# A change to a kernel

A Trainium2 kernel in raw Bass. Each change is traced through the code before it is run; then its result is given, and at the end why.

## The inputs

From the reference program:

~~~python
D_MODEL = 1024
BATCH = 1
SEQ = 256
DEPTH = 2
DEC_BATCH = 1
DEC_SEQ = 64
PAST_LEN = 256
CHUNK = 64
EPS = 1e-6
F32 = jnp.float32
D_RNN = 512
RNN_BLOCKS = 8
RNN_BLOCK = D_RNN // RNN_BLOCKS
CONV_W = 4
LRU_C = 8.0
D_POOL = 512
POOL_WINDOWS = (2, 4, 8, 16)
POOL_GROUPS = 4
POOL_GROUP = D_POOL // POOL_GROUPS
POOL_HIST = 15
N_HEADS = 8
HEAD_DIM = 64
ROT_DIM = HEAD_DIM // 4
ROPE_THETA = 500000.0
D_ATT = N_HEADS * 2 * HEAD_DIM
Q_BLOCK = 128
N_BRANCH = 3
IN_COLS = 2 * D_RNN + D_POOL + 3 * D_ATT + N_BRANCH * D_MODEL
PEER_HEADS = 8
D_KEY = 256
N_KEYS = 128
N_EXPERTS = N_KEYS * N_KEYS
PEER_TOPK = 16
PEER_BLOCK = 256
kernel_name = 'hybrid_rglru_pool_diffattn_peer_stream_step'
~~~

The reference program's inputs, by name, type and shape:

~~~text
x_prompt: float32 [1, 256, 1024]
x_sample: float32 [1, 64, 1024]
cache_k: float32 [2, 1, 256, 8, 2, 64]
cache_v: float32 [2, 1, 256, 8, 128]
state_conv: float32 [2, 1, 3, 512]
state_lru: float32 [2, 1, 512]
state_pool: float32 [2, 1, 15, 512]
norm1_g: float32 [2, 1024]
w_in: float32 [2, 1024, 7680]
conv_w: float32 [2, 4, 512]
conv_b: float32 [2, 512]
lru_wa: float32 [2, 8, 64, 64]
lru_ba: float32 [2, 512]
lru_wx: float32 [2, 8, 64, 64]
lru_bx: float32 [2, 512]
lru_L: float32 [2, 512]
pool_w: float32 [2, 4, 128, 128]
pool_scale: float32 [2, 512]
lam_q1: float32 [2, 64]
lam_k1: float32 [2, 64]
lam_q2: float32 [2, 64]
lam_k2: float32 [2, 64]
subln_g: float32 [2, 128]
proj_a: float32 [2, 512, 1024]
proj_b: float32 [2, 512, 1024]
proj_c: float32 [2, 1024, 1024]
w_out: float32 [2, 1024, 1024]
norm2_g: float32 [2, 1024]
peer_wq: float32 [2, 1024, 2048]
peer_subkeys: float32 [2, 2, 128, 128]
peer_u: float32 [2, 16384, 1024]
peer_v: float32 [2, 16384, 1024]
final_g: float32 [1024]
~~~

## The kernel

This version passes the check below. Parts that the changes do not touch are left out, as marked.

~~~python
from contextlib import ExitStack
import numpy as np
import concourse.bass as bass
from concourse import mybir
F32 = mybir.dt.float32
U32 = mybir.dt.uint32
ALU = mybir.AluOpType
ACT = mybir.ActivationFunctionType
AX_X = mybir.AxisListType.X
P = 128
DEPTH, D_MODEL, SEQ, DEC_SEQ, PAST = 2, 1024, 256, 64, 256
TOK = SEQ + DEC_SEQ
TILES = 3
TOKD = TILES * P
KC = D_MODEL // P
D_RNN = D_POOL = 512
RC = D_RNN // P
CONV_W, POOL_HIST, CHUNK = 4, 15, 64
HEADS, HD = 8, 64
# ... lines 20 to 24 left out
PH, NK, TOPK = 8, 128, 16
# ... lines 26 to 37 left out
ROW = dict(conv_state=0, pool_state=3, lru_state=18, conv_w=19, conv_b=23, lru_ba=24, lru_bx=25,
           lru_L=26, pool_scale=27)
NROW = 28
ST_CP, ST_PP, ST_CS, ST_PS, ST_LP, ST_LS = 0, 3, 18, 21, 36, 37
UNIT = 256
SLOTS = 5
# ... lines 44 to 50 stand in the diff
    + [x for h in range(PH - 2) for x in ((2, h), (1, h + 2))] + [(2, PH - 2), (2, PH - 1)]
UNITS = len(ORDER)
STEPS = [(n, g) for n, (t, _) in enumerate(ORDER) for g in range(PICKS_T[t] // GROUP)]
GROUPS = len(STEPS)
# ... lines 55 to 90 stand in the diff
    with ctx:
        def sb(name, shape, dt=F32):
            return ctx.enter_context(nc.sbuf_tensor(name, shape, dt))
        started = []
        def signal(name, per_layer, unit=1, start=0):
            s = Signal(ctx.enter_context(nc.semaphore(name)), per_layer, unit, start)
            if start:
                started.append(s)
            return s
        def landing(name, per_layer):
            return signal(name, per_layer, 16)
        def parts(name, size):
# ... lines 103 to 115 left out
            return cut
        X = sb("X", [P, TILES, D_MODEL])
# ... lines 118 to 130 stand in the diff
        SALL0 = cut(2 * PH, NK, at=0)
        HN0 = cut(D_MODEL)
# ... lines 133 to 135 left out
        CAND2 = cut(TOPK, TOPK)
        UVX = cut(ROW_UV)
# ... lines 138 to 145 stand in the diff
        RG = cut(RC, XC_W)
        IG = cut(RC, XC_W)
# ... lines 148 to 159 left out
        MT0 = cut(KC, P)
# ... lines 161 to 167 left out
        rows = cut(D_RNN, at=10672)
# ... lines 169 to 199 left out
        DG = GC[:, D_MODEL:D_MODEL + N_DG * CHUNK].rearrange("p (n c) -> p n c", n=N_DG)
# ... lines 201 to 216 left out
        IDX = sb("IDX", [P, 2, TOPK], U32)
# ... lines 218 to 226 left out
        def bank(i, a=0, b=512):
            return ps[:, i * 512 + a:i * 512 + b]
        setup = signal("setup", 0)
# ... lines 230 to 236 stand in the diff
        qkv_used = [signal(f"qkv_used{i}", HEADS // 2, start=1) for i in range(2)]
        cache_in = [landing(f"cache_in{i}", 2 * HEADS // 2) for i in range(2)]
        layer_done = signal("layer_done", 4, start=1)
# ... lines 240 to 249 left out
        nt_ev = signal("nt_ev", 2 * TILES * TURNS)
# ... lines 251 to 292 left out
        ga_ps = signal("ga_ps", GB * N_BRANCH)
# ... lines 294 to 304 stand in the diff
        mb_ev = signal("mb_ev", CHUNKS)
        mt_ready = signal("mt_ready", 1)
        xb_ps = signal("xb_ps", GB)
        xb_ev = signal("xb_ev", GB)
        x_done = signal("x_done", 2)
        wq012_in = [landing(f"wq012_in{i}", 1) for i in range(AHEAD)]
        wqh_in = landing("wqh_in", 2 * (PH - AHEAD))
        wqh_used = signal("wqh_used", 2 * (PH - AHEAD))
        pq_ps = signal("pq_ps", Q_BLOCKS)
        pq_ev = signal("pq_ev", Q_BLOCKS)
        sc_ps = signal("sc_ps", Q_BLOCKS)
        sc_ev = signal("sc_ev", Q_BLOCKS)
# ... lines 317 to 324 stand in the diff
        dg_ready = signal("dg_ready", PICKS)
        shifted = signal("shifted", 2)
# ... lines 327 to 334 stand in the diff
            def row(name, n=1):
                return rows[ROW[name]:ROW[name] + n, :]
            def diag(t, half):
                a = half * HD
                return t[a:a + HD, :, a:a + HD]
            def blocks(w, half):
                return w[l].rearrange("(c two) i j -> two i c j", two=2)[half]
# ... lines 342 to 365 left out
        small_in = landing("small_in", NSMALL)
        block = ctx.enter_context(nc.Block())
        @block.sync
        def _(sp):
            for t in range(2):
# ... lines 371 to 376 stand in the diff
                at = 0
                for k, src in enumerate(srcs):
                    c = src.shape[0] // P
                    i = sp.dma_start(W[:, slot, at:at + c, :], src.rearrange("(c p) n -> p c n", p=P))
                    at += c
                    i.then_inc(w_in_slot[slot].sem, 16)
            with sp.Fori(0, DEPTH) as l:
                def ff_unit(u):
# ... lines 385 to 399 stand in the diff
                with sp.Fori(0, HEADS // 2) as g:
                    for par in range(2):
                        h = g * 2 + par
                        sp.wait_ge(*qkv_used[par].at(l, g))
                        for part in range(3):
                            col = COL_Q + part * HEADS * HW + h * HW
                            sp.dma_start(
                                WQKV[par][:, :, part * HW:(part + 1) * HW],
                                w_in[l, :, bass.ds(col, HW)].rearrange("(c p) n -> p c n", p=P))\
# ... lines 409 to 411 left out
                            .then_inc(cache_in[par].sem, 16)
# ... lines 413 to 419 stand in the diff
                    sp.dma_start(two(W[:, slot].rearrange("p c n -> p (c n)")), src.rearrange("k p m -> p k m"))\
                        .then_inc(w_in_slot[slot].sem, 16)
                def half(i, src):
                    return sp.dma_start(WH[i].rearrange("p c n -> p (c n)"), src)
                for u in range(GB):
                    for b in range(5):
                        blocks(b, FF_USES[b] + u, merge_w[l, b, 2 * u:2 * u + 2])
                sp.wait_ge(*yt_ps.at(l, HEADS))
# ... lines 428 to 449 stand in the diff
                    half(5, query_w[l, 2 * AHEAD + n]).then_inc(wqh_in.sem, 16)
                def rest_out(u):
                    if u < 2:
                        for i in range(2 * u, 2 * u + 2):
# ... lines 454 to 476 stand in the diff
            sp.dma_start(y_sample[0], HN[2][0:DEC_SEQ, :]).then_inc(stored.sem, 16)
            sp.wait_ge(stored.sem, 3 * 16)
        @block.gpsimd
        def _(pool):
# ... lines 481 to 484 left out
            pool.memset(rows[:, :], 0.0).then_inc(setup.sem, 1)
# ... lines 486 to 501 left out
            pool.dma_start(PINV[:, :, :], pool_inv.partition_broadcast(P)).then_inc(loaded_t.sem, 16)
# ... lines 503 to 527 left out
            table = peer_uv.rearrange("l e d -> (l e) d")
            def gathers(l, n):
                t, first = ORDER[n][0], GROUP * STEPS.index((n, 0))
# ... lines 531 to 543 stand in the diff
                        rotary(l, g, par)
# ... lines 545 to 553 left out
                pool.drain().then_inc(layer_done.sem, 1)
                pool.wait_ge(*layer_done.at(l, 4))
        @block.tensor
        def _(pe):
            pe.wait_ge(setup.sem, 13)
            def norm_turn(l, n, tiles):
                for t in tiles:
                    pe.wait_ge(*hn_ready.at(l, n * TILES + t + 1))
                    for a in range(TURNS):
                        done = (n * TILES + t) * TURNS + a
                        if done >= 2:
                            pe.wait_ge(*nt_ev.at(l, done - 1))
                        for c in range(KC // TURNS):
                            i = pe.transpose(bank(TURN_BANK[n][t] + a, c * P, (c + 1) * P),
                                             HN[t][:, (a * KC // TURNS + c) * P:(a * KC // TURNS + c + 1) * P],
                                             ident[:, :])
                        i.then_inc(nt_ps.sem, 1)
            def qkv(l, h, par, tiles):
                for t in tiles:
# ... lines 573 to 584 left out
                    if t == TILES - 1:
                        pe.drain().then_inc(qkv_used[par].sem, 1)
            def gate(l, u, b):
                pe.wait_ge(*sga_ev.at(l, u * N_BRANCH + (b + 1 - N_BRANCH)))
                pe.wait_ge(*w_in_slot[b].at(l, FF_USES[b] + u + 1))
# ... lines 590 to 593 left out
                pe.drain().then_inc(w_used[b].sem, 1)
            def branches(l, u):
                pe.wait_ge(*m0_ev.at(l, u))
                pe.wait_ge(*w_in_slot[3].at(l, FF_USES[3] + u + 1))
# ... lines 598 to 601 left out
                pe.drain().then_inc(w_used[3].sem, 1)
                pe.wait_ge(*w_in_slot[4].at(l, FF_USES[4] + u + 1))
# ... lines 604 to 607 left out
                pe.drain().then_inc(w_used[4].sem, 1)
            def merged_turn(l, u):
# ... lines 610 to 614 left out
                                     ident[:, :])
# ... lines 616 to 651 stand in the diff
                    pe.wait_ge(*xb_ev.at(l, 1))
                pe.wait_ge(*w_in_slot[u % 2].at(l, BEFORE_REST[u % 2] + u // 2 + 1))
                for t in range(2):
                    for c in range(KC):
                        i = pe.matmul(two(bank(4 + u % 3, t * UNIT, (t + 1) * UNIT)), MT[:, c, t * P:(t + 1) * P],
                                      W2[u % 2][:, :, c, :], start=c == 0, stop=c == KC - 1)
                i.then_inc(xb_ps.sem, 1)
                pe.drain().then_inc(w_used[u % 2].sem, 1)
            def first_queries(l, h, k):
                if k == 0 and h >= 1:
                    pe.wait_ge(*sc_ev.at(l, h))
                if h >= AHEAD:
                    pe.wait_ge(*wqh_in.at(l, 2 * (h - AHEAD) + k + 1))
# ... lines 665 to 670 left out
                if k == 1:
                    i.then_inc(pq_ps.sem, 1)
                if h >= AHEAD:
                    pe.drain().then_inc(wqh_used.sem, 1)
# ... lines 675 to 679 left out
            def rest_queries(l, h):
                slot = h % 2
                pe.wait_ge(*sc_ev.at(l, PH + h - 1))
                pe.wait_ge(*w_in_slot[slot].at(l, BEFORE_Q[slot] + h // 2 + 1))
# ... lines 684 to 687 left out
                i.then_inc(pq_ps.sem, 1)
                pe.drain().then_inc(w_used[slot].sem, 1)
            def rest_scores(l, h):
                pe.wait_ge(*pq_ev.at(l, PH + h + 1))
# ... lines 692 to 696 left out
            def head(l, g, par, nxt):
# ... lines 698 to 751 left out
                pe.drain().then_inc(cache_free.sem, 1)
            def experts(l, s):
                t = ORDER[STEPS[s][0]][0]
                acc = ACC[t]
# ... lines 756 to 762 stand in the diff
                                for half in range(2):
                                    r = slice(half * CHUNK, (half + 1) * CHUNK)
                                    o = ((half + swap) % 2) * CHUNK
                                    n = (acc + 2 * half + d) * 512
# ... lines 767 to 774 stand in the diff
                    for k in range(2):
# ... lines 776 to 778 left out
                        for c in range(KC):
# ... lines 780 to 782 left out
                    pe.drain().then_inc(w_used[FF_SLOT[u]].sem, 1)
# ... lines 784 to 836 left out
                for u in range(GB):
                    branches(l, u)
                    if u + 1 < GB:
                        for b in range(N_BRANCH):
                            gate(l, u + 1, b)
# ... lines 842 to 858 stand in the diff
                    first_queries(l, 0, k)
# ... lines 860 to 866 stand in the diff
                    first_queries(l, 2, k)
                chunk(l, 2)
                first_scores(l, 2)
                for s in range(GROUPS):
# ... lines 871 to 876 left out
                    h = AHEAD + s // 4
                    if h < PH:
                        if s % 4 < 2:
                            first_queries(l, h, s % 4)
                        if s % 4 == 2:
# ... lines 882 to 888 stand in the diff
                        if at == 0:
                            if h == 0:
                                pe.wait_ge(*nt_ev.at(l, 2 * TILES * TURNS))
# ... lines 892 to 897 stand in the diff
        def _(act):
            act.wait_ge(setup.sem, 13)
            act.wait_ge(loaded_x.sem, 4 * 16)
            def squares(tiles):
                for t in tiles:
                    act.activation(HN[t], X[:, t, :], ACT.Square, accum_out=ss[:, t:t + 1])
                    act.drain()
                    act.activation(sd[:, t:t + 1], ss[:, t:t + 1], ACT.Sqrt, bias=eps_c[:, :], scale=1.0 / D_MODEL)\
                        .then_inc(sq_done.sem, 1)
            def turned(l, n, tiles):
                for t in tiles:
                    for a in range(TURNS):
                        act.wait_ge(*nt_ps.at(l, (n * TILES + t) * TURNS + a + 1))
                        act.activation(HT[:, a * KC // TURNS:(a + 1) * KC // TURNS, t * P:(t + 1) * P],
                                       bank(TURN_BANK[n][t] + a).rearrange("p (c k) -> p c k", k=P), ACT.Copy)\
                            .then_inc(nt_ev.sem, 1)
# ... lines 914 to 946 left out
            def weights(l, s):
                act.wait_ge(*av_ready.at(l, s + 1))
                act.activation(GV[:, :], AV[:, :], ACT.Gelu).then_inc(gv_ready.sem, 1)
# ... lines 950 to 962 stand in the diff
                        n, c = 2 * u + k, 2 * j + k
                        act.wait_ge(*ff_ps.at(l, n + 1))
                        src = bank(4 + n % 2, 0, TOK)
# ... lines 966 to 972 left out
                        act.drain().then_inc(ff_ev.sem, 1)
# ... lines 974 to 978 left out
                act.drain()
# ... lines 980 to 990 left out
                act.drain()
                for c in range(RC):
                    act.activation(DEC[:, c, :], RG[:, c, :], ACT.Exp, scale=nsp[:, c:c + 1])
                act.drain()
                for c in range(RC):
                    act.activation(RG[:, c, :], RG[:, c, :], ACT.Tanh, scale=nsp[:, c:c + 1])
                act.drain().then_inc(decay.sem, 1)
# ... lines 998 to 1014 left out
                def gates(u):
                    if u >= 2:
                        act.wait_ge(*m0_ev.at(l, u - 1))
                    for b in range(N_BRANCH):
                        act.wait_ge(*ga_ps.at(l, u * N_BRANCH + b + 1))
                        act.activation(SGA[:, u % 2, b, :], bank(b, 0, UNIT), ACT.Sigmoid).then_inc(sga_ev.sem, 1)
# ... lines 1021 to 1031 left out
                def chunk(c):
                    act.wait_ge(*cb_ps.at(l, c + 1))
                    if c >= 2:
                        act.wait_ge(*mb_ev.at(l, c - c % 2))
                    if c % 2 == 0:
                        act.activation(SG[:, 0:2, :], two(bank(4, 0, 2 * REST)), ACT.Sigmoid).then_inc(sb_ev.sem, 1)
                    else:
                        act.activation(SG[:, 2, :], bank(5, 0, REST), ACT.Sigmoid).then_inc(sb_ev.sem, 1)
                def first_queries(h):
                    act.wait_ge(*pq_ps.at(l, h + 1))
                    act.activation(QS[:, :, 0:P], two(bank(7, 0, 2 * P)), ACT.Copy).then_inc(pq_ev.sem, 1)
# ... lines 1043 to 1046 left out
                def rest_queries(h):
                    act.wait_ge(*pq_ps.at(l, PH + h + 1))
                    act.activation(QS[:, :, 0:UNIT], two(bank(4 + 2 * (h % 2))), ACT.Copy).then_inc(pq_ev.sem, 1)
                def rest_scores(h):
                    act.wait_ge(*sc_ps.at(l, PH + h + 1))
# ... lines 1052 to 1054 left out
                def shift(t):
                    act.wait_ge(*uv_free.at(l, DONE_T[t]))
# ... lines 1057 to 1061 left out
                act.wait_ge(*xa_ev.at(l, GB))
# ... lines 1063 to 1074 left out
                for s in range(GROUPS):
                    weights(l, s)
                    if s + AHEAD - 1 < CHUNKS:
                        chunk(s + AHEAD - 1)
                    h = AHEAD + s // 4
                    if h < PH:
                        if s % 4 == 2:
# ... lines 1082 to 1091 stand in the diff
                        rest_queries(h)
                    if 0 <= h < PH and at == 1:
# ... lines 1094 to 1100 left out
                    if s == BEGIN_T[1] + 1:
                        act.wait_ge(*x_done.at(l, 1))
                        squares([0])
                    if s * GROUP == DONE_T[1]:
                        shift(1)
# ... lines 1106 to 1111 stand in the diff
        @block.vector
        def _(dve):
            dve.wait_ge(setup.sem, 13)
            dve.wait_ge(loaded_x.sem, 4 * 16)
            def fence():
                dve.drain()
            def normed(l, n, t):
                dve.wait_ge(*sq_done.at(l, n * TILES + t + 1))
                dve.reciprocal(rstd[:, t:t + 1], sd[:, t:t + 1])
                fence()
                dve.wait_ge(*gain_in.at(l, n + 1))
                dve.scalar_tensor_tensor(out=HN[t], in0=X[:, t, :], scalar=rstd[:, t:t + 1],
                                         in1=G, op0=ALU.mult, op1=ALU.mult).then_inc(hn_ready.sem, 1)
            def head(l, g, par):
# ... lines 1126 to 1130 left out
                dve.drain().then_inc(kt_ev.sem, 1)
# ... lines 1132 to 1146 left out
                for t in range(TILES):
# ... lines 1148 to 1156 left out
                    dve.drain().then_inc(p_ready.sem, 1)
# ... lines 1158 to 1205 left out
            def indices(t, half):
# ... lines 1207 to 1232 left out
                dve.drain().then_inc(idx_ready.sem, 1)
            def gates(l, unit, half):
                dve.wait_ge(*gex_ready.at(l, unit + 1))
                dve.reciprocal(GRC[:, :], GSM[:, half:half + 1])
                fence()
                dve.tensor_scalar(GATE[:, :], GEX[:, half, :], GRC[:, :], None, ALU.mult)
                fence()
# ... lines 1240 to 1247 stand in the diff
                dve.wait_ge(*gv_ready.at(l, s + 1))
                a = g * GROUP
# ... lines 1250 to 1255 left out
                dve.drain().then_inc(wv_ready.sem, 1)
            def route(l, n, parts):
                t, h = ORDER[n]
                for part in parts:
                    if part == 0:
                        dve.wait_ge(*sc_ev.at(l, (PH if t else 0) + h + 1))
                        best_keys(t, h)
                    elif part == 1:
                        candidates()
                    elif part == 2:
                        best_pairs(l, n)
# ... lines 1267 to 1273 stand in the diff
                    dve.tensor_tensor(SG[:, 0:2, :], SG[:, 0:2, :], two(bank(6, 0, 2 * REST)), ALU.mult)
                    fence()
                    dve.tensor_tensor(SG[:, 0, :], SG[:, 0, :], SG[:, 1, :], ALU.add).then_inc(mb_ev.sem, 1)
                    fence()
                else:
                    dve.tensor_tensor(SG[:, 2, :], SG[:, 2, :], bank(5, REST, 2 * REST), ALU.mult)
                    fence()
                    dve.tensor_tensor(MT[:, dc, 0:REST], SG[:, 0, :], SG[:, 2, :], ALU.add).then_inc(mb_ev.sem, 1)
                    if c + 1 == CHUNKS:
                        fence()
                        dve.tensor_copy(MT[:, :, REST:2 * P], MT[:, :, P:REST]).then_inc(mt_ready.sem, 1)
            def rest_output(l, u):
                dve.wait_ge(*xb_ps.at(l, u + 1))
                x = X[:, 1:3, u * UNIT:(u + 1) * UNIT]
                dve.tensor_tensor(x, x, two(bank(4 + u % 3)), ALU.add).then_inc(xb_ev.sem, 1)
            def clear(t):
                dve.memset(ps[:, ACC[t] * 512:(ACC[t] + 4) * 512], 0.0).then_inc(acc_clear.sem, 1)
            def add_experts(l, t):
                dve.wait_ge(*uv_free.at(l, DONE_T[t]))
# ... lines 1293 to 1300 left out
                else:
# ... lines 1302 to 1310 stand in the diff
                    dve.tensor_tensor_reduce(LAMV[:, 2 * a, :], LAMV[:, 2 * a, :], LAMV[:, 2 * a + 1, :], 1.0, 0.0,
                                             ALU.mult, ALU.add, LD[:, a:a + 1])
                dve.tensor_tensor(SUBG[:, :], SUBG[:, :], LCON[:, 1:2], ALU.mult)
                dve.drain().then_inc(lam_dot.sem, 1)
# ... lines 1315 to 1326 left out
                dve.drain().then_inc(sp_in.sem, 1)
# ... lines 1328 to 1335 left out
                dve.wait_ge(*nt_ev.at(l, TILES * TURNS))
# ... lines 1337 to 1356 left out
                dve.drain().then_inc(xc_ready.sem, 1)
# ... lines 1358 to 1376 left out
                dve.drain().then_inc(d_ready.sem, 1)
# ... lines 1378 to 1384 left out
                dve.drain().then_inc(oma.sem, 1)
# ... lines 1386 to 1406 left out
                dve.drain().then_inc(so_ready.sem, 1)
# ... lines 1408 to 1416 left out
                dve.drain().then_inc(sso_ready.sem, 1)
# ... lines 1418 to 1423 left out
                dve.drain().then_inc(on_ready.sem, 1)
                for u in range(GB):
# ... lines 1426 to 1434 left out
                    dve.tensor_tensor(M0[:, u * UNIT:(u + 1) * UNIT], sg[0], sg[2], ALU.add).then_inc(m0_ev.sem, 1)
                for n in range(GB):
                    dve.wait_ge(*xa_ps.at(l, n + 1))
                    x = X[:, 0, n * UNIT:(n + 1) * UNIT]
# ... lines 1439 to 1446 stand in the diff
                    n, g = STEPS[s]
                    t = ORDER[n][0]
                    if g == 0:
                        gates(l, n, n % 2)
# ... lines 1451 to 1461 stand in the diff
                        clear(1)
                    if s == BEGIN_T[2] - 2:
                        dve.wait_ge(*sc_ev.at(l, Q_BLOCKS))
                        dve.nop(nofuse=True)
                        clear(2)
                    if s * GROUP == DONE_T[1] + GROUP:
                        add_experts(l, 1)
# ... lines 1469 to 1487 stand in the diff
def constants():
    pos = np.concatenate([np.arange(SEQ), PAST + np.arange(DEC_SEQ), PAST + np.arange(DEC_SEQ)])
# ... lines 1490 to 1494 left out
    pool_inv = (1.0 / counts).astype(np.float32)
# ... lines 1496 to 1498 left out
def kernel(**inputs):
# ... lines 1500 to 1505 left out
    rows = {"peer_uv": _np.concatenate([inputs["peer_u"], inputs["peer_v"]], axis=-1)}
    def blocks(w):
        l, d, m = w.shape
# ... lines 1509 to 1514 stand in the diff
    for name, a in [(n, inputs[n]) for n in _INS] + list(constants().items()) + list(rows.items()):
        a = _np.ascontiguousarray(a)
        arrays[f"in_{name}_dram"] = a
        args.append(nc.dram_tensor(f"in_{name}_dram", a.shape, _mybir.dt.from_np(a.dtype), kind="ExternalInput").ap())
    for i, shape in enumerate(_OUTS):
        args.append(nc.dram_tensor(f"out_{i}_dram", shape, _mybir.dt.float32, kind="ExternalOutput").ap())
# ... lines 1521 to 1523 left out
~~~

## The check

Each version is built for the chip and then run in the instruction-level simulator with its race detector on. The run must end, and the outputs must be finite and agree with the reference within bounds. A version can fail by a data race, a semaphore race, a deadlock, NaN or inf, wrong values, a read of memory that it has not written, or a refusal by the build. The simulator fills memory that was never written with NaN and refuses most reads of bytes that still belong to an earlier tile.

## Change 1, to the kernel above

~~~diff
--- before.py
+++ after.py
@@ -44,7 +44,6 @@
 HB = D_RNN // UNIT
 GB = D_MODEL // UNIT
 GROUP = 4
-RING = 10
 ROW_UV = 2 * D_MODEL
 PICKS_T = (TOPK, TOPK, TOPK // 2)
 ORDER = [(0, h) for h in range(PH)] + [(1, 0), (1, 1)]\
@@ -55,36 +54,47 @@
 PICKS = GROUPS * GROUP
 DONE_T = [GROUP * (1 + max(s for s, (n, _) in enumerate(STEPS) if ORDER[n][0] == t)) for t in range(TILES)]
 BEGIN_T = [min(s for s, (n, _) in enumerate(STEPS) if ORDER[n][0] == t) for t in range(TILES)]
-RING_USES = [(PICKS - r + RING - 1) // RING for r in range(RING)]
+JOIN = [0] * 10 + [84, 160]
+SLOT_OF, PREV, NTH = [], [], []
+for _p in range(PICKS):
+    _last = [max([q for q in range(_p) if SLOT_OF[q] == r], default=r - len(JOIN)) if JOIN[r] <= _p else PICKS
+             for r in range(len(JOIN))]
+    _r = _last.index(min(_last))
+    PREV.append(max(_last[_r], -1))
+    NTH.append(SLOT_OF.count(_r))
+    SLOT_OF.append(_r)
+RING_USES = [SLOT_OF.count(r) for r in range(len(JOIN))]
 N_DG = 8
 ACC = (0, 0, 4)
 FF_UNITS = ((0, 0), (0, 1), (2, 0), (2, 1), (1, 0), (1, 1))
-FF_SLOT = (2, 0, 1, 3, 4, 2)
+FF_SLOT = (0, 2, 3, 4, 1, 0)
 FF_NTH = (0, 0, 0, 0, 0, 1)
-FF_USES = [1, 1, 2, 1, 1]
-BEFORE_OUT = [FF_USES[i] + GB for i in range(SLOTS)]
-BEFORE_REST = [BEFORE_OUT[i] + (i < GB) for i in range(SLOTS)]
+FF_USES = [2, 1, 1, 1, 1]
+BEFORE_REST = [FF_USES[i] + GB for i in range(SLOTS)]
 BEFORE_Q = [BEFORE_REST[i] + 2 for i in range(2)]
 SLOT_USES = [BEFORE_Q[i] + PH // 2 for i in range(2)] + BEFORE_REST[2:]
 CHUNKS = 2 * KC
+KEPT = 2
+BLOCK_OF = [KC - KEPT + i if i < KEPT else i - KEPT for i in range(KC)]
 REST = TOK - P
 CHUNK_W = ((0, 1, 3), (2, 4))
 AHEAD = 3
 OUT_STEP = CHUNKS - 2
-Q_STEP = OUT_STEP + GB + 3
+TURN_STEP = OUT_STEP + GB + 2
+Q_STEP = TURN_STEP + 2
 Q_BLOCKS = 2 * PH
 TURNS = 2
-TURN_BANK = ((2, 2, 2), (4, 4, 6))
+TURN_BANK = ((2, 2, 2), (2, 4, 6))
 class Signal:
     def __init__(self, sem, per_layer, unit=1, start=0):
         self.sem, self.per_layer, self.unit, self.start = sem, per_layer, unit, start
     def at(self, l, n):
         return self.sem, (l * self.per_layer + n) * self.unit + self.start
 def build(nc, x_prompt, x_sample, cache_k, cache_v, state_conv, state_lru, state_pool,
-          norm1_g, w_in, conv_w, conv_b, lru_wa, lru_ba, lru_wx, lru_bx, lru_L,
+          w_in, conv_w, conv_b, lru_wa, lru_ba, lru_wx, lru_bx, lru_L,
           pool_w, pool_scale, lam_q1, lam_k1, lam_q2, lam_k2, subln_g,
-          norm2_g, peer_subkeys,
-          final_g, rot_table, pool_inv, layer_consts, peer_uv, merge_w, out_w, query_w,
+          peer_subkeys,
+          rot_table, pool_inv, layer_consts, peer_uv, gains, merge_w, out_w, query_w,
           y_prompt, y_sample, k_prompt, v_prompt, conv_prompt, lru_prompt, pool_prompt,
           k_sample, v_sample, conv_sample, lru_sample, pool_sample):
     ctx = ExitStack()
@@ -118,13 +128,15 @@
         HT = sb("HT", [P, KC, TOKD])
         GC = sb("GC", [P, ROW_UV])
         G = GC[:, 0:D_MODEL]
+        def two(a):
+            return a.rearrange("p (k n) -> p k n", k=2)
         cut = parts("YT_SALL", 16 * TOK)
         YT = cut(16, TOK)
         SALL12 = cut(2, 2 * PH, NK, at=0)
         SHIFT = cut(D_MODEL)
         W = sb("W", [P, SLOTS, KC, UNIT])
         W2 = [W[:, i].rearrange("p c n -> p (c n)").rearrange("p (k c n) -> p k c n", k=2, c=KC) for i in range(SLOTS)]
-        WH = [W2[i // 2][:, i % 2] for i in range(6)]
+        WH = [W2[i][:, k] for i in (0, 1, 3) for k in range(2)]
         cut = parts("WQKV_E", 2 * KC * 3 * HW)
         WQKV = cut(2, KC * 3 * HW)
         WQKV = [WQKV[:, i, :].rearrange("p (c n) -> p c n", c=KC) for i in range(2)]
@@ -138,8 +150,9 @@
         cut = parts("MIX_RINGS", 8 * ROW_UV)
         MIX = cut(8, ROW_UV)
         HN = [HN0, MIX[:, 0, 0:D_MODEL], MIX[:, 0, D_MODEL:ROW_UV]]
-        UV = [MIX[:, i, :] for i in range(1, 5)] + [W[:, i].rearrange("p c n -> p (c n)") for i in (3, 4)]\
-            + [UVX] + [MIX[:, i, :] for i in (5, 6, 7)]
+        WF = [W[:, i].rearrange("p c n -> p (c n)") for i in range(SLOTS)]
+        UV = [MIX[:, i, :] for i in range(1, 5)] + [UVX] + [MIX[:, i, :] for i in (5, 6, 7)] + [WF[i] for i in (2, 4, 3, 1)]
+        OUTW = [two(x).rearrange("p k (c n) -> p k c n", c=KC) for x in (MIX[:, 1, :], MIX[:, 2, :], UVX, MIX[:, 0, :])]
         WQ012 = [MIX[:, i, :].rearrange("p (k c n) -> p k c n", k=2, c=KC) for i in (5, 6, 7)]
         XA = cut(RC, XA_W, at=0)
         XC = cut(RC, XC_W)
@@ -230,7 +243,7 @@
         loaded_x = landing("loaded_x", 0)
         loaded_t = landing("loaded_t", 0)
         gain_in = landing("gain_in", 2)
-        gain_used = signal("gain_used", 1)
+        gain_used = signal("gain_used", 2)
         w_in_slot = [landing(f"w_in_slot{i}", SLOT_USES[i]) for i in range(SLOTS)]
         w_used = [signal(f"w_used{i}", SLOT_USES[i], start=1) for i in range(SLOTS)]
         qkv_in = [landing(f"qkv_in{i}", 3 * HEADS // 2) for i in range(2)]
@@ -294,11 +307,12 @@
         sga_ev = signal("sga_ev", GB * N_BRANCH, start=N_BRANCH)
         pa_ps = signal("pa_ps", GB)
         m0_ev = signal("m0_ev", GB, start=1)
+        outw_in = [landing(f"outw_in{i}", 1) for i in range(GB)]
         mta_ps = signal("mta_ps", GB)
         mta_ev = signal("mta_ev", GB)
         xa_ps = signal("xa_ps", GB)
         xa_ev = signal("xa_ev", GB)
-        half_in = [landing(f"half_in{i}", KC) for i in range(5)]
+        half_in = [landing(f"half_in{i}", KC - KEPT) for i in range(5)]
         half_used = [signal(f"half_used{i}", KC) for i in range(5)]
         cb_ps = signal("cb_ps", CHUNKS)
         sb_ev = signal("sb_ev", CHUNKS)
@@ -317,8 +331,8 @@
         best_ready = signal("best_ready", UNITS)
         gex_ready = signal("gex_ready", UNITS)
         idx_ready = signal("idx_ready", UNITS)
-        uv_in = [landing(f"uv_in{i}", RING_USES[i]) for i in range(RING)]
-        uv_free = signal("uv_free", PICKS, start=RING)
+        uv_in = [landing(f"uv_in{i}", RING_USES[i]) for i in range(len(JOIN))]
+        uv_free = signal("uv_free", PICKS)
         av_ready = signal("av_ready", GROUPS)
         gv_ready = signal("gv_ready", GROUPS)
         wv_ready = signal("wv_ready", GROUPS)
@@ -327,8 +341,6 @@
         acc_clear = signal("acc_clear", TILES)
         y_ready = signal("y_ready", 0)
         stored = landing("stored", 0)
-        def two(a):
-            return a.rearrange("p (k n) -> p k n", k=2)
         def bcast(row):
             return row.partition_broadcast(P)
         def small_loads(l):
@@ -371,6 +383,7 @@
                 sp.dma_start(X[:, t, :], x_prompt[0, t * P:(t + 1) * P, :]).then_inc(loaded_x.sem, 16)
             sp.dma_start(X[0:CHUNK, 2, :], x_sample[0]).then_inc(loaded_x.sem, 16)
             sp.dma_start(X[CHUNK:P, 2, :], x_sample[0]).then_inc(loaded_x.sem, 16)
+            sp.dma_start(G, bcast(gains[0])).then_inc(gain_in.sem, 16)
             sp.wait_ge(setup.sem, 8)
             def unit(l, slot, n, srcs):
                 sp.wait_ge(*w_used[slot].at(l, n))
@@ -385,15 +398,14 @@
                     kind, j = FF_UNITS[u]
                     unit(l, FF_SLOT[u], FF_NTH[u],
                          [w_in[l, :, kind * D_RNN + j * UNIT:kind * D_RNN + (j + 1) * UNIT]])
-                for u in range(3):
-                    ff_unit(u)
+                ff_unit(0)
                 sp.wait_ge(*layer_done.at(l, 0))
-                sp.dma_start(G, bcast(norm1_g[l])).then_inc(gain_in.sem, 16)
+                sp.nop(nofuse=True)
                 loads = small_loads(l)
                 assert len(loads) == NSMALL
                 for dst, src in loads:
                     sp.dma_start(dst, src).then_inc(small_in.sem, 16)
-                for u in range(3, 3 * HB):
+                for u in range(1, 3 * HB):
                     ff_unit(u)
                 sp.wait_ge(*nt_ev.at(l, TILES * TURNS))
                 sp.nop(nofuse=True)
@@ -413,7 +425,9 @@
                         sp.dma_start(CV[par], cache_v[l, 0, :, h].rearrange("(t p) e -> p t e", p=P))\
                             .then_inc(cache_in[par].sem, 16)
                 sp.wait_ge(*gain_used.at(l, 1))
-                sp.dma_start(G, bcast(norm2_g[l])).then_inc(gain_in.sem, 16)
+                sp.nop(nofuse=True)
+                sp.dma_start(G, gains[bass.ds(l * 2 + 1, 1)].rearrange("a d -> (a d)").partition_broadcast(P))\
+                    .then_inc(gain_in.sem, 16)
                 def blocks(slot, n, src):
                     sp.wait_ge(*w_used[slot].at(l, n))
                     sp.nop(nofuse=True)
@@ -428,22 +442,24 @@
                 sp.nop(nofuse=True)
                 sp.wait_ge(*kv_stored.at(l, HEADS))
                 sp.nop(nofuse=True)
+                for u in range(GB):
+                    sp.dma_start(OUTW[u].rearrange("p k c n -> p k (c n)"),
+                                 out_w[l, 2 * u:2 * u + 2].rearrange("k p m -> p k m")).then_inc(outw_in[u].sem, 16)
                 for h in range(AHEAD):
                     sp.dma_start(WQ012[h].rearrange("p k c n -> p k (c n)"),
                                  query_w[l, 2 * h:2 * h + 2].rearrange("k p m -> p k m")).then_inc(wq012_in[h].sem, 16)
-                for u in range(GB):
-                    blocks(u, BEFORE_OUT[u], out_w[l, 2 * u:2 * u + 2])
                 def chunk_weights(c):
+                    dc = c // 2
                     for i in CHUNK_W[c % 2]:
-                        if c < 2:
-                            sp.wait_ge(*w_used[i // 2].at(l, BEFORE_REST[i // 2]))
+                        if dc == KEPT:
+                            sp.wait_ge(*half_used[(0, 0, 1, 1, 3)[i]].at(l, 1 + (0, 1, 0, 1, 0)[i]))
                         else:
-                            sp.wait_ge(*half_used[i].at(l, c // 2))
+                            sp.wait_ge(*half_used[i].at(l, dc))
                         sp.nop(nofuse=True)
-                        half(i, merge_w[l, i, c // 2]).then_inc(half_in[i].sem, 16)
+                        half(i, merge_w[l, i, BLOCK_OF[dc]]).then_inc(half_in[i].sem, 16)
                 def query_half(n):
                     if n == 0:
-                        sp.wait_ge(*w_used[2].at(l, BEFORE_REST[2]))
+                        sp.wait_ge(*half_used[3].at(l, KEPT))
                     else:
                         sp.wait_ge(*wqh_used.at(l, n))
                     sp.nop(nofuse=True)
@@ -454,23 +470,19 @@
                             sp.wait_ge(*half_used[i].at(l, KC))
                             sp.nop(nofuse=True)
                     blocks(u % 2, BEFORE_REST[u % 2] + u // 2, out_w[l, 2 * u:2 * u + 2])
-                for c in range(AHEAD):
-                    chunk_weights(c)
                 for s in range(4 * (PH - AHEAD)):
-                    if s + AHEAD < CHUNKS:
-                        chunk_weights(s + AHEAD)
                     if s % 4 < 2:
                         query_half(s // 4 * 2 + s % 4)
+                    if 2 * KEPT <= s + AHEAD + 1 < CHUNKS:
+                        chunk_weights(s + AHEAD + 1)
                     if 0 <= s - OUT_STEP + 1 < GB:
                         rest_out(s - OUT_STEP + 1)
                 for h in range(PH):
                     blocks(h % 2, BEFORE_Q[h % 2] + h // 2, query_w[l, 2 * h:2 * h + 2])
-                sp.wait_ge(*half_used[4].at(l, KC))
+                sp.wait_ge(*gain_used.at(l, 2))
                 sp.nop(nofuse=True)
-                sp.wait_ge(*wqh_used.at(l, 2 * (PH - AHEAD)))
-                sp.nop(nofuse=True)
-            sp.wait_ge(*layer_done.at(DEPTH, 0))
-            sp.dma_start(G, bcast(final_g)).then_inc(gain_in.sem, 16)
+                sp.dma_start(G, gains[bass.ds(l * 2 + 2, 1)].rearrange("a d -> (a d)").partition_broadcast(P))\
+                    .then_inc(gain_in.sem, 16)
             sp.wait_ge(y_ready.sem, 1)
             for t in range(2):
                 sp.dma_start(y_prompt[0, t * P:(t + 1) * P, :], HN[t]).then_inc(stored.sem, 16)
@@ -531,13 +543,23 @@
                 pool.wait_ge(*idx_ready.at(l, n + 1))
                 for j in range(PICKS_T[t]):
                     p = first + j
-                    if RING - AHEAD <= p < RING:
-                        pool.wait_ge(*pq_ps.at(l, p - (RING - AHEAD) + 1))
-                    pool.wait_ge(*uv_free.at(l, p + 1 - RING))
+                    r = SLOT_OF[p]
+                    if NTH[p] == 0:
+                        if r in (5, 6, 7):
+                            pool.wait_ge(*pq_ps.at(l, r - 4))
+                        if r in (8, 9):
+                            pool.wait_ge(*cb_ps.at(l, 2 * KEPT))
+                        if r == 10:
+                            pool.wait_ge(*half_used[4].at(l, KC))
+                            pool.nop(nofuse=True)
+                            pool.wait_ge(*wqh_used.at(l, 2 * (PH - AHEAD)))
+                        if r == 11:
+                            pool.wait_ge(*w_used[1].at(l, SLOT_USES[1]))
+                    else:
+                        pool.wait_ge(*uv_free.at(l, PREV[p] + 1))
                     pool.nop(nofuse=True)
-                    pool.indirect_dma_start(UV[p % RING], None, table,
-                                            bass.IndirectOffsetOnAxis(IDX[:, n % 2, j:j + 1], 0))\
-                        .then_inc(uv_in[p % RING].sem, 16)
+                    pool.indirect_dma_start(UV[r], None, table, bass.IndirectOffsetOnAxis(IDX[:, n % 2, j:j + 1], 0))\
+                        .then_inc(uv_in[r].sem, 16)
             with pool.Fori(0, DEPTH) as l:
                 with pool.Fori(0, HEADS // 2) as g:
                     for par in range(2):
@@ -616,36 +638,37 @@
                 i.then_inc(mta_ps.sem, 1)
             def first_output(l, n, cs):
                 for c in cs:
-                    i = pe.matmul(two(bank(n, 0, UNIT)), MT0[:, c, :], W2[n][:, :, c, :],
+                    i = pe.matmul(two(bank(n, 0, UNIT)), MT0[:, c, :], OUTW[n][:, :, c, :],
                                   start=c == 0, stop=c == KC - 1, skip_group_check=True)
                 if cs[-1] == KC - 1:
                     i.then_inc(xa_ps.sem, 1)
-                    pe.drain().then_inc(w_used[n].sem, 1)
-            def chunk(l, c):
+            def chunk(l, c, parts=(0, 1)):
                 dc = c // 2
-                if c >= 2:
-                    pe.wait_ge(*sb_ev.at(l, c - 1))
-                    pe.wait_ge(*mb_ev.at(l, c - 1))
-                def product(to, i, rows, moving):
+                def weights(i):
+                    if dc < KEPT:
+                        return W2[i][:, dc]
+                    pe.wait_ge(*half_in[i].at(l, dc - KEPT + 1))
+                    return WH[i]
+                def product(to, w, rows, moving):
                     for n, r in enumerate(rows):
-                        m = pe.matmul(to, WH[i][:, r, :], moving[:, r if moving is HT else r + off, P:TOK],
-                                      start=n == 0, stop=n == len(rows) - 1)
+                        m = pe.matmul(to, w[:, r, :], moving[:, r, P:TOK], start=n == 0, stop=n == len(rows) - 1)
                     return m
-                off = 0
-                if c % 2 == 0:
-                    for b in range(2):
-                        pe.wait_ge(*half_in[b].at(l, dc + 1))
-                        product(bank(4, b * REST, (b + 1) * REST), b, range(KC), HT).then_inc(half_used[b].sem, 1)
-                    pe.wait_ge(*half_in[3].at(l, dc + 1))
-                    product(bank(6, 0, REST), 3, range(RC), YT)
-                    product(bank(6, REST, 2 * REST), 3, range(RC, 2 * RC), YT).then_inc(half_used[3].sem, 1)
-                else:
-                    pe.wait_ge(*half_in[2].at(l, dc + 1))
-                    product(bank(5, 0, REST), 2, range(KC), HT).then_inc(half_used[2].sem, 1)
-                    pe.wait_ge(*half_in[4].at(l, dc + 1))
-                    off = 2 * RC
-                    product(bank(5, REST, 2 * REST), 4, range(HEADS), YT).then_inc(half_used[4].sem, 1)
-                pe.drain().then_inc(cb_ps.sem, 1)
+                if 0 in parts:
+                    if c >= 2:
+                        pe.wait_ge(*sb_ev.at(l, c - 1))
+                        pe.wait_ge(*mb_ev.at(l, c - 1))
+                    for b in ((0, 1), (2,))[c % 2]:
+                        product(bank((4, 4, 5)[b], (b % 2) * REST, (b % 2 + 1) * REST), weights(b), range(KC), HT)\
+                            .then_inc(half_used[b].sem, 1)
+                if 1 in parts:
+                    if c % 2 == 0:
+                        w = weights(3)
+                        product(bank(6, 0, REST), w, range(RC), YT)
+                        product(bank(6, REST, 2 * REST), w, range(RC, 2 * RC), YT).then_inc(half_used[3].sem, 1)
+                    else:
+                        product(bank(5, REST, 2 * REST), weights(4), range(HEADS), YT[:, 2 * RC:4 * RC, :])\
+                            .then_inc(half_used[4].sem, 1)
+                    pe.drain().then_inc(cb_ps.sem, 1)
             def rest_output(l, u):
                 pe.wait_ge(*mt_ready.at(l, 1))
                 if u == 3:
@@ -756,7 +779,7 @@
                 for p in range(s * GROUP, (s + 1) * GROUP, 2):
                     pe.wait_ge(*dg_ready.at(l, p + 2))
                     pe.nop(nofuse=True)
-                    pair = [(UV[(p + i) % RING][:, D_MODEL:ROW_UV], DG[:, (p + i) % N_DG, :]) for i in range(2)]
+                    pair = [(UV[SLOT_OF[p + i]][:, D_MODEL:ROW_UV], DG[:, (p + i) % N_DG, :]) for i in range(2)]
                     for a, b in ((pair[0], pair[1]),) if t < 2 else ((pair[0], pair[0]), (pair[1], pair[1])):
                         for d in range(2):
                             for swap, (v, w) in enumerate((a, b)):
@@ -767,8 +790,9 @@
                                     pe.matmul(ps[o:o + CHUNK, n:n + 512], w[r, :], v[r, d * 512:(d + 1) * 512],
                                               start=False, stop=False, skip_group_check=True)
                     pe.drain().then_inc(uv_free.sem, 2)
+            norm_turn(0, 0, range(2))
             with pe.Fori(0, DEPTH) as l:
-                norm_turn(l, 0, range(TILES))
+                norm_turn(l, 0, [2])
                 pe.wait_ge(*nt_ev.at(l, TILES * TURNS))
                 def ff(u):
                     pe.wait_ge(*w_in_slot[FF_SLOT[u]].at(l, FF_NTH[u] + 1))
@@ -842,17 +866,18 @@
                         merged_turn(l, u)
                 pe.wait_ge(*sga_ev.at(l, GB * N_BRANCH))
                 pe.wait_ge(*mta_ev.at(l, GB - 1))
-                for n in range(3):
-                    pe.wait_ge(*w_in_slot[n].at(l, BEFORE_OUT[n] + 1))
-                    if n < 2:
-                        first_output(l, n, range(KC - 2))
+                for n in range(2):
+                    pe.wait_ge(*outw_in[n].at(l, 1))
+                    first_output(l, n, range(KC - 2))
                 merged_turn(l, GB - 1)
+                pe.wait_ge(*outw_in[2].at(l, 1))
                 first_output(l, 2, range(KC - 2))
                 pe.wait_ge(*mta_ev.at(l, GB))
                 for n in range(3):
                     first_output(l, n, range(KC - 2, KC))
-                pe.wait_ge(*w_in_slot[3].at(l, BEFORE_OUT[3] + 1))
+                pe.wait_ge(*outw_in[3].at(l, 1))
                 first_output(l, 3, range(KC))
+                chunk(l, 0, [0])
                 norm_turn(l, 1, [0])
                 pe.wait_ge(*nt_ev.at(l, (TILES + 1) * TURNS))
                 for k in range(2):
@@ -860,7 +885,7 @@
                 first_scores(l, 0)
                 for k in range(2):
                     first_queries(l, 1, k)
-                chunk(l, 0)
+                chunk(l, 0, [1])
                 first_scores(l, 1)
                 chunk(l, 1)
                 for k in range(2):
@@ -882,7 +907,7 @@
                             first_scores(l, h)
                     if 0 <= s - OUT_STEP < GB:
                         rest_output(l, s - OUT_STEP)
-                    if s == OUT_STEP + GB + 1:
+                    if s == TURN_STEP:
                         norm_turn(l, 1, [1, 2])
                     h, at = divmod(s - Q_STEP, 2)
                     if 0 <= h < PH:
@@ -892,6 +917,10 @@
                             rest_queries(l, h)
                         else:
                             rest_scores(l, h)
+                    if s == GROUPS - 2:
+                        pe.wait_ge(*x_done.at(l, 2))
+                        norm_turn(l + 1, 0, [0])
+                norm_turn(l + 1, 0, [1])
                 pe.drain().then_inc(layer_done.sem, 1)
                 pe.wait_ge(*layer_done.at(l, 4))
         @block.scalar
@@ -950,13 +979,15 @@
                 act.wait_ge(*wv_ready.at(l, s + 1))
                 for j in range(GROUP):
                     p = s * GROUP + j
-                    act.wait_ge(*uv_free.at(l, p + 1 - N_DG))
+                    if p >= N_DG:
+                        act.wait_ge(*uv_free.at(l, p + 1 - N_DG))
                     act.activation(DG[:, p % N_DG, :], twins[:, 0:CHUNK], ACT.Copy, scale=WV[:, j:j + 1])\
                         .then_inc(dg_ready.sem, 1)
             squares([0, 1])
+            turned(0, 0, range(2))
             with act.Fori(0, DEPTH) as l:
                 squares([2])
-                turned(l, 0, range(TILES))
+                turned(l, 0, [2])
                 def ff(u):
                     kind, j = FF_UNITS[u]
                     for k in range(2):
@@ -1082,10 +1113,10 @@
                             first_queries(h)
                         if s % 4 == 3:
                             first_scores(h)
-                    if s == OUT_STEP + GB:
+                    if s == TURN_STEP - 1:
                         act.wait_ge(*xb_ev.at(l, GB))
                         squares([1, 2])
-                    if s == OUT_STEP + GB + 2:
+                    if s == TURN_STEP + 1:
                         turned(l, 1, [1, 2])
                     h, at = divmod(s - Q_STEP - 1, 2)
                     if 0 <= h < PH and at == 0:
@@ -1106,6 +1137,8 @@
                     if s * GROUP == DONE_T[1] + 2 * GROUP:
                         act.wait_ge(*x_done.at(l, 2))
                         squares([1])
+                    if s == GROUPS - 1:
+                        turned(l + 1, 0, range(2))
                 act.drain().then_inc(layer_done.sem, 1)
                 act.wait_ge(*layer_done.at(l, 4))
             squares([2])
@@ -1240,8 +1273,8 @@
             def dots(l, t, s):
                 for j in range(GROUP):
                     p = s * GROUP + j
-                    dve.wait_ge(*uv_in[p % RING].at(l, p // RING + 1))
-                    u = UV[p % RING][:, 0:D_MODEL]
+                    dve.wait_ge(*uv_in[SLOT_OF[p]].at(l, NTH[p] + 1))
+                    u = UV[SLOT_OF[p]][:, 0:D_MODEL]
                     dve.tensor_tensor_reduce(u, u, HN[t], 1.0, 0.0, ALU.mult, ALU.add, AV[:, j:j + 1])
                 dve.drain().then_inc(av_ready.sem, 1)
             def weigh(l, t, g, s):
@@ -1267,7 +1300,7 @@
                     else:
                         indices(t, n % 2)
             def chunk(l, c):
-                dc = c // 2
+                dc = BLOCK_OF[c // 2]
                 dve.wait_ge(*sb_ev.at(l, c + 1))
                 dve.nop(nofuse=True)
                 if c % 2 == 0:
@@ -1302,9 +1335,10 @@
                     dve.tensor_tensor(X[:, t, :], X[:, t, :], sums[0], ALU.add)
                     fence()
                     dve.tensor_tensor(X[:, t, :], X[:, t, :], sums[1], ALU.add)
+            for t in range(2):
+                normed(0, 0, t)
             with dve.Fori(0, DEPTH) as l:
-                for t in range(TILES):
-                    normed(l, 0, t)
+                normed(l, 0, 2)
                 dve.drain().then_inc(gain_used.sem, 1)
                 dve.wait_ge(*small_in.at(l, NSMALL))
                 for a in range(2):
@@ -1439,8 +1473,10 @@
                     dve.tensor_tensor(x, x, bank(n, 0, UNIT), ALU.add).then_inc(xa_ev.sem, 1)
                 fence()
                 normed(l, 1, 0)
+                route(l, 0, range(4))
+                dve.wait_ge(*nt_ev.at(l, (TILES + 1) * TURNS))
+                dve.nop(nofuse=True)
                 clear(0)
-                route(l, 0, range(4))
                 chunk(l, 0)
                 route(l, 1, range(4))
                 for s in range(GROUPS):
@@ -1451,11 +1487,16 @@
                     dots(l, t, s)
                     if s + AHEAD - 2 < CHUNKS:
                         chunk(l, s + AHEAD - 2)
-                    if 0 <= s - OUT_STEP - 1 < GB:
-                        rest_output(l, s - OUT_STEP - 1)
-                    if s == OUT_STEP + GB + 1:
+                    if 0 <= s - OUT_STEP - 2 < GB:
+                        rest_output(l, s - OUT_STEP - 2)
+                    if s == TURN_STEP:
                         normed(l, 1, 1)
                         normed(l, 1, 2)
+                        dve.drain().then_inc(gain_used.sem, 1)
+                    if s == BEGIN_T[1] + 3:
+                        normed(l + 1, 0, 0)
+                    if s == GROUPS - 1:
+                        normed(l + 1, 0, 1)
                     if s == BEGIN_T[1]:
                         add_experts(l, 0)
                         dve.drain().then_inc(x_done.sem, 1)
@@ -1469,19 +1510,18 @@
                         dve.drain().then_inc(x_done.sem, 1)
                     if n + 2 < UNITS:
                         k = 4 * GROUP // PICKS_T[t]
-                        route(l, n + 2, range(g * k, (g + 1) * k))
+                        late = (0, 0, 2, 3, 4) if n + 2 == PH else range(0, 5 * k, k)
+                        route(l, n + 2, range(late[g], late[g + 1]))
                     weigh(l, t, g, s)
                 add_experts(l, 2)
                 dve.drain().then_inc(layer_done.sem, 1)
                 dve.wait_ge(*layer_done.at(l, 4))
-            for t in range(TILES):
-                normed(DEPTH, 0, t)
+            normed(DEPTH, 0, 2)
             dve.drain().then_inc(y_ready.sem, 1)
 _INS = ['x_prompt', 'x_sample', 'cache_k', 'cache_v', 'state_conv', 'state_lru', 'state_pool',
-        'norm1_g', 'w_in', 'conv_w', 'conv_b', 'lru_wa', 'lru_ba', 'lru_wx', 'lru_bx', 'lru_L',
+        'w_in', 'conv_w', 'conv_b', 'lru_wa', 'lru_ba', 'lru_wx', 'lru_bx', 'lru_L',
         'pool_w', 'pool_scale', 'lam_q1', 'lam_k1', 'lam_q2', 'lam_k2', 'subln_g',
-        'norm2_g', 'peer_subkeys',
-        'final_g']
+        'peer_subkeys']
 _OUTS = [(1, 256, 1024), (1, 64, 1024),
          (2, 1, 256, 8, 2, 64), (2, 1, 256, 8, 128), (2, 1, 3, 512), (2, 1, 512), (2, 1, 15, 512),
          (2, 1, 64, 8, 2, 64), (2, 1, 64, 8, 128), (2, 1, 3, 512), (2, 1, 512), (2, 1, 15, 512)]
@@ -1509,6 +1549,8 @@
         return w.reshape(l, d // P, P, m // P, P).transpose(0, 3, 2, 1, 4).reshape(l, m // P, P, d)
     gates = [inputs["w_in"][:, :, COL_G + b * D_MODEL:COL_G + (b + 1) * D_MODEL] for b in range(N_BRANCH)]
     proj_ab = _np.concatenate([inputs["proj_a"], inputs["proj_b"]], axis=1)
+    rows["gains"] = _np.concatenate([*(inputs[n][l:l + 1] for l in range(DEPTH) for n in ("norm1_g", "norm2_g")),
+                                     inputs["final_g"].reshape(1, D_MODEL)])
     rows["merge_w"] = _np.stack([blocks(w) for w in (*gates, proj_ab, inputs["proj_c"])], axis=1)
     rows["out_w"] = blocks(inputs["w_out"])
     rows["query_w"] = blocks(inputs["peer_wq"])
~~~

### Trace

1. Diff in order.
- Constants: `RING` becomes 12 slots with `JOIN`, `SLOT_OF`, `PREV`, `NTH`. `FF_SLOT` and `FF_USES` permuted, `BEFORE_OUT` gone. `KEPT = 2`, `BLOCK_OF`, `TURN_STEP`, a new `Q_STEP`, `TURN_BANK`.
- Arguments: the gains come from one `gains` tensor.
- Buffers: `WH` moves to `W` slots 0, 1, 3. `UV` gains `WF` slots. `OUTW` lies in MIX 1, 2, `UVX`, MIX 0.
- Signals: `outw_in` new, `gain_used` 2 per layer, `half_in` 6 per layer, `uv_free` without start.
- SP: gain loads, out weights, chunk weights, query halves.
- Pool: first-use waits per slot, then `uv_free` at `PREV`.
- PE: chunks split in parts, `OUTW`, turns of layer l+1 inside layer l.
- ACT: squares and turns follow `TURN_STEP`, layer l+1 turned at the last step.
- DVE: `normed(l + 1, ...)` inside the layer, `clear(0)` later, `rest_output` one step later, `late` for unit 8.

2. The numbers. PICKS_T is (16, 16, 8) and GROUP is 4, so units take 4, 4 and 2 steps. `ORDER` has eight tile-0 units (steps 0 to 31), then (1,0) and (1,1) (steps 32 to 39), then (2,0) from step 40. So BEGIN_T[1] = 32, BEGIN_T[2] = 40. Six pairs of 2 + 4 steps end at 76, and two tile-2 units end at 80: GROUPS = 80, PICKS = 320. OUT_STEP = 14, TURN_STEP = 14 + 4 + 2 = 20, Q_STEP = 22. Before the change Q_STEP was 14 + 4 + 3 = 21. All remaining query blocks therefore move one step later.

3. Does a first gather overwrite `OUTW`? Slots 0, 1 and 4 are MIX 1, MIX 2 and `UVX`, with no first-use wait of their own. Pool waits `idx_ready.at(l, n + 1)`. DVE produces the first one in `route(l, 0, range(4))`, after `normed(l, 1, 0)` and after `dve.wait_ge(*xa_ps.at(l, n + 1))` for all four n. All `first_output` matmuls are then complete. The wait on `xa_ps` closes it.

4. Are slots 8 and 9 free? They are W 2 and W 4. The kept blocks there are read by chunks with dc 0 and 1, that is chunks 0 to 3, and `pool.wait_ge(*cb_ps.at(l, 2 * KEPT))` waits for four drains. Closed. Slot 10 is W 3: `half_used[4]` at KC covers WH[4], and `wqh_used` at 10 covers WH[5]. Closed.

5. Do the chunk halves land over live kept weights? At dc = 2, WH[0] is W2[0][:, 0], last read by branch 0 at dc 0: `half_used[0]` at 1. WH[1] is W2[0][:, 1], read at dc 1: `half_used[0]` at 2. WH[2] and WH[3] follow the same way on branch 1, and WH[4] on branch 3 at 1. The table `(0, 0, 1, 1, 3)` with `1 + (0, 1, 0, 1, 0)` gives exactly these. `query_half(0)` writes W2[3][:, 1] after `half_used[3]` at 2. The kept blocks are the last merge blocks, 6 and 7, as `BLOCK_OF` says. No fault.

6. `clear(0)` writes banks 0 to 3 while the norm turn used bank 2 on. `dve.wait_ge(*nt_ev.at(l, (TILES + 1) * TURNS))` orders it behind ACT's reads. The l+1 turn of tile 0 at step 78 writes banks 2 and 3, which are tile 1's accumulators. `pe.wait_ge(*x_done.at(l, 2))` comes after `add_experts(l, 1)` at step 77. Closed.

7. Can `route` of unit 8 hang because of the shift? ACT takes `divmod(s - Q_STEP - 1, 2)` = divmod(s - 23, 2). Queries of h = 0 come at s = 23, and the at == 1 branch at s = 24. In the ACT loop `weights(l, s)` comes first. Its line numbers are consecutive: def, `av_ready` wait and Gelu are 947 to 949, and old line 950 is `act.wait_ge(*wv_ready.at(l, s + 1))`. So ACT cannot pass `weights(l, 24)` until DVE has done `weigh(l, t, g, 24)`. DVE's `route` stands before `weigh`. A part 0 at step 24 waiting for `sc_ev` 9 would be a cycle. `late = (0, 0, 2, 3, 4)` moves part 0 to step 25, where `weigh` 24 is behind it. This one closes.

8. Is there another DVE wait on `sc_ev` before `weigh` with the same tight step? `if s == BEGIN_T[2] - 2:` is step 38, with `dve.wait_ge(*sc_ev.at(l, Q_BLOCKS))`, count 16 in the layer, then `clear(2)`, then `route`, and last `weigh(l, t, g, s)`. The 16th score block is h = 7 of the rest. On ACT, s - 23 = 15 gives h = 7, at = 1, s = 38. With the old Q_STEP it was s - 22 = 15, s = 37, a step earlier, which is why the wait at 38 could be met.

9. Following step 38. PE side: `rest_scores(7)` at s - 22 = 15, s = 37, needing `pq_ev` 16 from ACT's `rest_queries(7)` at s = 37. That is available. ACT then enters step 38: `weights(l, 38)` waits `av_ready` 39 (DVE's `dots` at 38, done before the clear), runs the Gelu, then waits `wv_ready` 39. DVE increments that only at the end of `weigh(38)`. DVE stands at `sc_ev` 16, with ACT having given 15. ACT's score copy for h = 7 comes after `weights(l, 38)` in its program order, in the at == 1 branch. ACT waits for DVE and DVE waits for ACT.

10. Could something else supply the 16th `sc_ev`? Its per-layer count is Q_BLOCKS = 16, two sets of eight. The first set belongs to `first_scores`, the second to `rest_scores`. The body of the at == 1 branch and the increment itself are left out, but the printed waits `sc_ps.at(l, PH + h + 1)` and `if 0 <= h < PH and at == 1:` fix the place. No earlier block runs twice, so the count at DVE's wait stays at 15. Each engine's stream is in program order, so no reordering rescues it.

11. Does anything fail before step 38? Unit 9 routes from step 28 and wants `sc_ev` 10, given at ACT step 26. `normed(l + 1, 0, 0)` at step 35 wants the gain row loaded after `gain_used` 2 (step 20) and after SP's last query block, which waits for `rest_queries(5)` at PE step 32. These are reachable. `squares([0])` at ACT 33 gives its `sq_done`. No race appears in the printed lines up to there.

12. Weighing. The slot, weight and bank moves close on printed waits. The one-step shift of `Q_STEP` was accounted for in unit 8 by `late`, but not in the wait for `sc_ev` 16 at step 38. That cycle occurs on every schedule, in the first layer. The forecast is a hang, DVE before `clear(2)` and ACT in `weights(l, 38)`, with the other engines stopping behind them.

Verdict before the run: it deadlocks (chance of passing: 4 in 100).

### Result

The version deadlocked.

~~~text
DeadlockException: Deadlock detected!
simulate(): machine quiescent with 5 timeline(s) still parked — deadlock:
  Core 0: ACT waits for DVE, DVE waits for ACT.
  The program has branches, so an instruction said to be still to come may never run.
  Core 0: ACT is stuck at I-9231 (RegisterAlu, just before kernel.py:984): wv_ready (Sem232) is 38 and must be >= 39. DVE I-10826 (Drain, just before kernel.py:1278) adds 1 on each pass of its loop, and DVE is stuck in that loop at I-12162; 79 more instructions would add to it.
  Core 0: DVE is stuck at I-12162 (EventSemaphore, just before kernel.py:1323): sc_ev (Sem213) is 15 and must be >= 16. ACT I-8250 (Activation, kernel.py:1076) adds 1 on each pass of its loop, and ACT is stuck in that loop at I-9231; 15 more instructions would add to it.
  Core 0: SP is stuck at I-78 (EventSemaphore, just before kernel.py:407): layer_done (Sem121) is 1 and must be >= 5. PL I-3353 (Drain, just after kernel.py:561) would add 1, but comes 638 instructions after I-2217, where PL is stuck; 3 more instructions would add to it.
  Core 0: PL is stuck at I-2217 (EventSemaphore, just before kernel.py:561): uv_free (Sem229) is 152 and must be >= 153. PE I-4604 (Drain, just before kernel.py:790) adds 2 on each pass of its loop, and PE is stuck in that loop at I-6439; 159 more instructions would add to it.
  ... the rest is left out
~~~

## Trying a fix

Step 9 found it: ACT parks on `wv_ready` 38 of 39, DVE on `sc_ev` 15 of 16. The new `Q_STEP` moved the last score copy to step 38. The repair tried lets DVE finish `weigh` 38 before waiting; step 39 still precedes tile 2's experts.

~~~diff
--- before.py
+++ after.py
@@ -1502,5 +1502,5 @@
                         dve.drain().then_inc(x_done.sem, 1)
                         clear(1)
-                    if s == BEGIN_T[2] - 2:
+                    if s == BEGIN_T[2] - 1:
                         dve.wait_ge(*sc_ev.at(l, Q_BLOCKS))
                         dve.nop(nofuse=True)
~~~

At step 39 DVE has already given `wv_ready` 39, so ACT can leave `weights(l, 38)` and give `sc_ev` 16. The same wait still guards `clear(2)`, which comes one step before `BEGIN_T[2]`. The risk is the left-out use of `acc_clear`, likely at tile 2's start, and the turns of layer l+1 near steps 78 and 79, which this run never reached. Their printed waits appear to close. Chance of passing: 85 in 100.

The patched version passed the check.

The pass confirms the cause and bears out the forecast: the cycle at step 38 is gone, and the turns of layer l+1 ran through. The patched version was not run on a chip. The patch cures the fault and gives up one step of lead for `clear(2)`. A `Q_STEP` back at 21 would also put the 16th score copy ahead of `weights(l, 38)`, but it takes back a line of the change and was not run. The try's "likely" on `acc_clear` rests on left-out lines.

## Why change 1 failed

The rule comes from the code and the message: each queue runs in program order, so a wait that stands before the signal its producer needs can never be met. Before the change, the 16th score copy came one ACT step earlier, ahead of the `weights` call that needs DVE's `weigh`. A chip would hang too, since the Trainium skill's page on debugging hangs counts unsatisfiable semaphore waits among the usual causes. Not run on a chip.

The trace in hindsight. The trace's forecast was right, and steps 8 and 9 decided it. Steps 9 and 10 lean on the left-out body of the `at == 1` branch for the increment; the printed count of 15 settles that doubt. Step 7 is confirmed in part by the first run, which got past unit 8's wait. The slot and weight uses of steps 4 and 5 and the `clear(0)` of step 6 lie before step 38, so that run had passed them in the first layer; the layer l+1 turn of step 6, at step 78, lay beyond where it stopped. The patched version's pass found no fault in any of them in the simulator.

To carry over. When a step constant such as `Q_STEP` moves a producer one step later, recompute every wait on its semaphore, and check whether the waiter stands before a signal that the producer needs first, directly or through another engine.
